# A change to a kernel

A Trainium2 kernel in Tile for eight cores. Each change is traced through the code before it is run; then its result is given, and at the end why.

## The inputs

From the reference program:

~~~python
D_MODEL = 1024
BATCH = 1
SEQ = 1024
DEPTH = 1
D_CONV = 512
CONV_K = 3
N_HEADS = 8
HEAD_DIM = 64
D_ATTN = N_HEADS * HEAD_DIM
N_IDX_HEADS = 8
IDX_DIM = 64
TOPK_MAX = 256
Q_BLOCK = 128
N_BUCKETS = 32
MAX_EXACT = 16
MAX_DISTANCE = 128
D_FF = -(-8 * D_MODEL // (3 * 256)) * 256
EPS = 1e-6
PROJ_SIZES = (
    D_CONV, D_CONV, D_CONV,
    D_ATTN, HEAD_DIM, HEAD_DIM,
    N_IDX_HEADS * IDX_DIM, IDX_DIM,
    N_IDX_HEADS,
    D_MODEL, D_MODEL,
)
N_PROJ = int(sum(PROJ_SIZES))
PROJ_SPLITS = [int(v) for v in np.cumsum(PROJ_SIZES)[:-1]]
DEPTH_2 = 2
N_A = DEPTH_2 // 2
N_B = DEPTH_2 - N_A
EXPAND = 2
A_WIDTH = EXPAND * D_MODEL
POOL_WINDOWS = (2, 4, 8, 16)
N_POOL_GROUPS = len(POOL_WINDOWS)
GROUP_WIDTH = A_WIDTH // N_POOL_GROUPS
N_HEADS_2 = D_MODEL // HEAD_DIM
N_KV_HEADS = max(1, N_HEADS_2 // 8)
GQA_GROUPS = N_HEADS_2 // N_KV_HEADS
B_WIDTH = N_HEADS_2 * HEAD_DIM
WINDOW = 128
BLOCK = 128
NEG_INF = -1e30
_drawn_inputs = setup_float32
def setup_float32(seed=0):
    out = dict(first_inputs(seed))
    for name, value in second_inputs(seed + 1).items():
        if name != "x":
            out[name + "_2"] = value
    return out
def setup_float32(seed=0):
    import zlib
    import numpy as np
    out = dict(_drawn_inputs(seed))
    spreads = {}
    factors = {'b_gate': 8.0,
     'g_ffn': 4.18,
     'g_final': 2.687,
     'norm_g_2': 4.14,
     'ada_b_2': 3.817,
     'a_scale_2': 3.036,
     'kv_norm_g_2': 8.0,
     'kv_ada_b_2': 8.0,
     'b_sinks_2': 37.023,
     'rel_bias_2': 3.197}
    for name, (base, spread) in spreads.items():
        noise = np.random.default_rng([zlib.crc32(name.encode()), seed]).standard_normal(out[name].shape)
        drawn = base * np.exp(spread * noise) if base else spread * noise
        out[name] = __import__('jax').numpy.asarray(drawn.astype(out[name].dtype))
    for name, factor in factors.items():
        out[name] = (out[name] * factor).astype(out[name].dtype)
    return out
def setup_inputs():
    return {k: jnp.asarray(v).astype(jnp.bfloat16) for k, v in setup_float32(0).items()}
~~~

## The kernel

This version passes the check below. Parts that the changes do not touch are left out, as marked.

~~~python
import math
import numpy as np
import ml_dtypes
import concourse.bass as bass
from concourse import mybir
from concourse.replica_groups import get_cc_xor_peer_info
BF = mybir.dt.bfloat16
F32 = mybir.dt.float32
H16 = mybir.dt.float16
AF = mybir.ActivationFunctionType
ALU = mybir.AluOpType
AX = mybir.AxisListType
P = 128
NEG = -1e30
ALL = ("core_a", "core_b", "hbm")
GROUPS = [list(range(8))]
def input_shard_spec():
    return {
        "x": (None, ALL, None),
        "ada_w_2": (None, None, ALL),
        "ada_b_2": (None, ALL),
        "kv_ada_w_2": (None, ALL),
        "kv_ada_b_2": (ALL,),
        "w_ffn_gate": (None, None, "hbm"),
        "w_ffn_up": (None, None, "hbm"),
        "w_ffn_down": (None, "hbm", None),
    }
def _bucket(n):
    n = np.maximum(n, 0)
    large = 16 + (np.log(np.maximum(n, 1).astype(np.float32) / np.float32(16))
                  / np.float32(math.log(8)) * np.float32(16)).astype(np.int32)
    return np.where(n < 16, n, np.minimum(large, 31)).astype(np.int64)
C_CM, C_FLAG, C_W = 0, 1024, 1036
C_BAND, C_BANDH = 0, 512
# ... lines 35 to 84 left out
N_BIS = 12
RING = 9
def kernel(tc, ins, outs):
# ... lines 88 to 95 left out
    with ExitStack() as es:
        sb = es.enter_context(tc.sbuf_pool(name="sb", bufs=1))
        wp = es.enter_context(tc.sbuf_pool(name="wp", bufs=RING))
        tmp = es.enter_context(tc.sbuf_pool(name="tmp", bufs=2))
        ps = es.enter_context(tc.psum_pool(name="ps", bufs=4))
        ps2 = es.enter_context(tc.psum_pool(name="ps2", bufs=2))
        dp = es.enter_context(tc.tile_pool(name="dp", bufs=1, space=bass.MemoryType.DRAM))
        uid = [0]
        def nm(s):
            uid[0] += 1
            return f"{s}_{uid[0]}"
        cur = [sb]
        def S(shape, dt=BF, name="t", tag=None, bufs=None):
            return cur[0].tile(shape, dt, name=nm(name), tag=tag or nm(name), bufs=bufs)
        def G(shape, dt=BF, name="t"):
            return sb.tile(shape, dt, name=nm(name), tag=nm(name))
        def T(shape, dt=BF, tag="t", bufs=None):
            return tmp.tile(shape, dt, name=nm(tag), tag=tag, bufs=bufs)
        def PS(shape, dt=F32):
            return ps.tile(shape, dt, name=nm("ps"), tag="ps")
        def PS2(shape=(P, 1024), dt=F32):
            return ps2.tile(list(shape), dt, name=nm("ps2"), tag="ps2")
        DEP = mybir.DependencyInfo(mybir.DependencyClass.Sync, mybir.DependencyReason.DATA)
        NOSYNC = mybir.DependencyInfo(mybir.DependencyClass.NoSync, mybir.DependencyReason.DATA)
        issued = []
        hold = []
        def wdma(out, in_):
            d = nc.sync.dma_start(out=out, in_=in_)
            if len(issued) >= 2:
                tc.add_manual_dep(d.ins, issued[-2].ins.name, DEP, reason="two loads in flight")
            while hold:
                tc.add_manual_dep(d.ins, getattr(hold[-1], 'ins', hold.pop()).name, DEP, reason="exchange first")
            issued.append(d)
        def W8(src2d, c0, n=512, k0=0, nk=8):
            t = wp.tile([P, nk, n], BF, name=nm("w"), tag="w")
            wdma(t[:], src2d.rearrange("(k p) f -> p k f", p=P)[:, k0:k0 + nk, c0:c0 + n])
            return t
        def W4(src2d, k0, nk=4):
            t = wp.tile([P, nk, 1024], BF, name=nm("w"), tag="w")
            wdma(t[:], src2d.rearrange("(k p) f -> p k f", p=P)[:, k0:k0 + nk, :])
            return t
        mm = nc.tensor.matmul
        V = nc.vector
        xs = G([P, 1024], BF, "xs")
        nc.sync.dma_start(out=xs[:], in_=ins["x"][0])
        st16 = G([P, 2 * P], H16, "st16")
        nc.scalar.dma_start(out=st16[:], in_=stat16[:, :])
        id16, flip16 = st16[:, 0:P], st16[:, P:2 * P]
        V1 = G([16, P], BF, "V1")
        nc.scalar.dma_start(out=V1[0:8, :], in_=ins["g_mix"][:, :].flatten().rearrange("(a p) -> a p", p=P))
        warm = G([P, 1], F32, "warm")
        V.memset(warm[:], 0.0)
        nc.scalar.activation(warm[:], warm[:], AF.Exp)
        wz16 = G([P, 512], H16, "wz16")
        V.memset(wz16[:], 0.0)
        def keep_warm(n):
            t = PS([P, 512])
            for _ in range(n):
                mm(t[:], lhsT=wz16[:, 0:P], rhs=wz16[:], start=True, stop=True)
        keep_warm(16)
        w_in = ins["w_in"][0]
        wv_ = w_in.rearrange("(k p) f -> p k f", p=P)
        w_kv1 = wp.tile([P, 8, 200], BF, name=nm("w"), tag="w")
        wdma(w_kv1[:, :, 128:200], wv_[:, :, 2688:2760])
        w_iq = W8(w_in, 2176)
        wdma(w_kv1[:, :, 0:128], wv_[:, :, 2048:2176])
        w_q = W8(w_in, 1536)
        st = G([P, 2 * P + 768], BF, "st")
        nc.sync.dma_start(out=st[:], in_=stat_tab[:, :])
        ident, flip = st[:, 0:P], st[:, P:2 * P]
        nc.sync.dma_start(out=V1[8:16, :], in_=ins["c_2"][:, :].flatten().rearrange("(a p) -> a p", p=P))
        rows = [("b_gate", ins["b_gate"], 16), ("conv_w", ins["conv_w"][0], 12),
                ("g_ffn", ins["g_ffn"], 8), ("norm_g_2", ins["norm_g_2"], 16), ("a_scale_2", ins["a_scale_2"], 16),
                ("kv_norm_g_2", ins["kv_norm_g_2"], 8), ("g_final", ins["g_final"], 8), ("final_g_2", ins["final_g_2"], 8)]
        V2 = G([92, P], BF, "V2")
# ... lines 171 to 192 left out
        VT = G([P, 92], F32, "VT")
        def vec(name, k, n=1):
            return VT[:, off[name] + k:off[name] + k + n]
        off["g_mix"], off["c_2"] = 76, 84
        ph = ExitStack()
        cur[0] = ph.enter_context(tc.sbuf_pool(name="p1", bufs=1))
        def newton(v):
            r = S([P, 1], F32, "rstd")
            w = S([P, 1], F32, "rw")
            it = S([P, 1], mybir.dt.int32, "ri")
            V.tensor_scalar(it[:], v.bitcast(mybir.dt.int32), 1, None, ALU.logical_shift_right)
            V.tensor_scalar(r[:].bitcast(mybir.dt.int32), it[:], -1.0, 1597463007.0, ALU.mult, ALU.add)
            for c in (3.0, 12.0):
                V.scalar_tensor_tensor(w[:], r[:], v, r[:], ALU.mult, ALU.mult)
                V.scalar_tensor_tensor(r[:], w[:], -c, r[:], ALU.add, ALU.mult)
            return r
        def sumsq(aps, accs):
            for a, c in zip(aps, accs):
                j = T([P, a.shape[-1]], BF, "junk")
                nc.scalar.activation(j[:], a, AF.Square, scale=0.5, accum_out=c)
        def rstd_halves(aps):
            ss = S([P, 2], F32, "ss")
            sumsq(aps, [ss[:, 0:1], ss[:, 1:2]])
            return rstd_of(ss)
        def rstd_of(ss):
            v = S([P, 1], F32, "rv")
            V.tensor_scalar(v[:], ss[:, 0:1], ss[:, 1:2], 256e-6, ALU.add, ALU.add)
            return newton(v[:])
        def halves(t):
            return [t[:, 0:512], t[:, 512:1024]]
        def cast16(src):
            xn = T([P, 1024], H16, "xn")
            for a, b in zip(halves(xn), halves(src)):
                V.tensor_copy(a, b)
            return xn
        def scaleT(xn, r):
            dg = T([P, P], H16, "dg")
            V.tensor_scalar(dg[:], id16, r[:], None, ALU.mult)
            ta, tb, tc_ = PS([P, 4, P]), PS([P, 1, P]), PS([P, 3, P])
            for k in (0, 1, 2, 3, 5, 6, 7, 4):
                t = ta[:, k, :] if k < 4 else tb[:, 0, :] if k == 4 else tc_[:, k - 5, :]
                mm(t, lhsT=xn[:, k * P:(k + 1) * P], rhs=dg[:], start=True, stop=True)
            return ta, tb, tc_
        def transpose8(src_bf):
            tp = PS([P, 8, P], H16)
            for k in range(8):
                nc.tensor.transpose(tp[:, k, :], src_bf[:, k * P:(k + 1) * P], id16)
            return tp
        def gT(tp, name, out):
            ta, tb, tc_ = tp
            V.tensor_tensor(out[:, 0:4, :], ta[:], vec(name, 0, 4).unsqueeze(2).to_broadcast([P, 4, P]), ALU.mult)
            for k in range(5, 8):
                nc.scalar.activation(out[:, k, :], tc_[:, k - 5, :], AF.Copy, scale=vec(name, k))
            V.tensor_scalar(out[:, 4, :], tb[:, 0, :], vec(name, 4), None, ALU.mult)
        def modT(tp, A, B, out):
            ta, tb, tc_ = tp
            for k in range(4):
                V.tensor_scalar(out[:, k, :], ta[:, k, :], A[:, k:k + 1], B[:, k:k + 1], ALU.mult, ALU.add)
            for k in (5, 6, 7, 4):
                t = tb[:, 0, :] if k == 4 else tc_[:, k - 5, :]
                nc.scalar.activation(out[:, k, :], t, AF.Identity, bias=B[:, k:k + 1], scale=A[:, k:k + 1])
        v1p = PS([P, 8])
        mm(v1p[:], lhsT=V1[0:8, :], rhs=st16[0:8, 0:8], start=True, stop=True)
        nc.scalar.activation(VT[:, 76:84], v1p[:], AF.Copy)
        xs16 = cast16(xs)
        rstd = rstd_halves(halves(xs))
        hT = S([P, 8, P], H16, "hT")
        gT(scaleT(xs16, rstd), "g_mix", hT)
        def dup(c):
            wd = T([P, 8, 2, 64], H16, "wd")
            V.tensor_copy(wd[:], w_kv1[:, :, c:c + 64].unsqueeze(2).to_broadcast([P, 8, 2, 64]))
            return wd
        def proj_dup(dst, wd):
            for k in range(8):
                mm(dst, lhsT=wd[:, k, :, :].rearrange("p a b -> p (a b)"), rhs=hT[:, k, :], start=k == 0, stop=k == 7)
        trig = [None]
        def gather(src, f, tag=None):
            ev = S([P, 8, f], H16, "ev", tag)
            with tc.collective(replica_groups=GROUPS, shared_outs=[ev[:]], sems=1) as cc:
                (recv,) = cc.sems
                cc.remote_dma_broadcast_einops(ev[:], src, remote_sem=recv, repeat="R p f -> S p R f")
                trig[0] = cc.last_trigger
                cc.wait_inc(recv, 16, acquire=[ev[:]])
            return ev
        def exchange(parts):
            with tc.collective(replica_groups=GROUPS, shared_outs=[d for d, _ in parts], sems=len(parts),
                               alternate_barrier_sems=True) as cc:
                for arm in tc.SwitchCoreId([mybir.EngineType.Pool], n=128):
                    pi = get_cc_xor_peer_info(arm.logical, 1, node_id_4=arm.node_id_4)
                    for sem, (d, s_) in zip(cc.sems, parts):
                        cc.remote_dma(d, s_, remote_sem=sem, pid=pi.peer_pid, routing_id=pi.peer_routing_id,
                                      dma_engine_mask=pi.peer_dma_mask)
                    n = pi.peer_dma_mask.bit_count()
                for sem, (d, _) in zip(cc.sems, parts):
                    cc.wait_inc(sem, n, acquire=[d])
        pik = S([P, P], H16, "pik")
        kk = PS([P, P])
        proj_dup(kk[:], dup(128))
        V.tensor_copy(pik[:], kk[:])
        ev_ik = gather(pik[:], P)
        hold.append(trig[0])
        trig_ik = trig[0]
        vw = PS([P, 72])
        for k in range(8):
            mm(vw[:, 64:72], lhsT=hT[:, k, :], rhs=w_kv1[:, k, 192:200], start=k == 0, stop=k == 7)
        iws = S([P, 8], F32, "iws")
        V.tensor_copy(iws[:], vw[:, 64:72])
        diw = S([P, 8, P], H16, "diw")
        for h in range(8):
            V.tensor_scalar(diw[:, h, :], id16, iws[:, h:h + 1], None, ALU.mult)
        iqT = S([P, 8, P], H16, "iqT")
        qT = S([P, 8, P], H16, "qT")
        nc.gpsimd.memset(iqT[:], 0.0)
        nc.gpsimd.memset(qT[:], 0.0)
        def projT(dst, w, sc):
            pq = PS([P, 4, P])
            for i in range(4):
                for k in range(8):
                    mm(pq[:, i, :], lhsT=w[:, k, i * P:(i + 1) * P], rhs=hT[:, k, :], start=k == 0, stop=k == 7)
            for b in range(2):
                pr = slice(b * 64, b * 64 + 64)
                d = dst[pr].rearrange("p (a b) f -> p b a f", b=2)[:, b]
                if b or dst is qT:
                    nc.scalar.activation(d, pq[pr], AF.Copy, scale=sc)
                else:
                    V.tensor_scalar(d, pq[pr], sc, None, ALU.mult)
        projT(iqT, w_iq, 1.0)
        pkv = S([P, 192], H16, "pkv")
        kk2 = PS([P, P])
        proj_dup(kk2[:], dup(0))
        vw2 = PS([P, 64])
        for k in range(8):
            mm(vw2[:], lhsT=hT[:, k, :], rhs=w_kv1[:, k, 64:128], start=k == 0, stop=k == 7)
        nc.scalar.activation(pkv[:, 0:P], kk2[:], AF.Copy)
        nc.scalar.activation(pkv[:, P:192], vw2[:], AF.Copy)
        ev_kv = gather(pkv[:], 192)
        projT(qT, w_q, 0.125)
        cvp = PS([P, 8])
        mm(cvp[:], lhsT=V1[0:16, :], rhs=st16[0:16, 8:16], start=True, stop=True)
        nc.scalar.activation(VT[:, 84:92], cvp[:], AF.Copy)
        csT = S([P, 8], H16, "csT")
        th = S([P, 8], F32, "th")
        cv = vec("c_2", 0, 8)
        nc.scalar.activation(th[:], cv, AF.Tanh, scale=0.5)
        nc.gpsimd.tensor_scalar(th[:], th[:], 1.0, 0.5, ALU.add, ALU.mult)
        nc.gpsimd.tensor_tensor(csT[:], th[:], cv, ALU.mult)
        v2p = PS([P, 76])
        mm(v2p[:], lhsT=V2[0:76, :], rhs=st16[0:76, 0:76], start=True, stop=True)
        nc.scalar.activation(VT[:, 0:76], v2p[:], AF.Copy)
        dcw = S([P, 12, P], H16, "dcw")
        for i in range(12):
            nc.gpsimd.tensor_scalar(dcw[:, i, :], id16, vec("conv_w", i), None, ALU.mult)
        rot_ik = S([P, 8, P], H16, "rot_ik")
        rot_kv = S([P, 8, 192], H16, "rot_kv")
        for j in range(8):
            idx = (pid + (j + 1)) % 8
            V.tensor_copy(rot_ik[:, j, :], ev_ik[:, bass.ds(idx, 1), :].rearrange("p a f -> p (a f)"))
        for j in range(8):
# ... lines 351 to 354 left out
        tc.add_manual_dep(d.ins, trig_ik.ins.name, DEP, reason="exchange first")
        sc_ps = PS2()
        s_sb = S([P, 1024], F32, "s_sb", "sbuf0", 1)
        ext = S([P, 4], F32, "ext")
        dpb, rlb = {}, {}
        def s_qk(i):
            hf, h = i // 8, i % 8
            pr = slice((h % 2) * 64, (h % 2) * 64 + 64)
            dpb[i] = PS([P, 512])
            mm(dpb[i][:], lhsT=iqT[:, h, :], rhs=rot_ik[:, hf * 4:(hf + 1) * 4, :], start=True, stop=True)
        def s_relu(i):
            rl = rlb[i] = T([P, 512], H16, "rl", 4)
            if i and (i % 2 == 0 or i in (11, 13)):
                nc.scalar.activation(rl[:], dpb.pop(i)[:], AF.Relu)
            else:
                V.tensor_scalar(rl[:], dpb.pop(i)[:], 0.0, None, ALU.max)
        def s_sum(i):
            hf, h = i // 8, i % 8
            cs = slice(hf * 512, (hf + 1) * 512)
            mm(sc_ps[:, cs], lhsT=diw[:, h, :], rhs=rlb.pop(i)[:], start=h == 0, stop=h == 7)
        def s_ext(hf):
            cs = slice(hf * 512, (hf + 1) * 512)
            V.tensor_tensor_reduce(s_sb[:, cs], sc_ps[:, cs], cm[:, cs], 1.0, -3e38, ALU.add, ALU.max, ext[:, hf:hf + 1])
            V.tensor_reduce(ext[:, 2 + hf:3 + hf], sc_ps[:, cs], AX.X, ALU.min)
        with tc.manual_schedule(engines={mybir.EngineType.PE, mybir.EngineType.DVE, mybir.EngineType.Activation}):
# ... lines 380 to 382 left out
                    s_relu(i)
                if i >= 3:
                    s_sum(i - 3)
                if i == 11:
                    s_ext(0)
            s_ext(1)
        r1p = PS([8, 384])
        mm(r1p[:], lhsT=rb1[:], rhs=st[0:32, 256:640], start=True, stop=True)
        r2p = PS([16, 384])
        mm(r2p[:], lhsT=rb2[:], rhs=st[0:33, 640:1024], start=True, stop=True)
        R1 = S([8, 384], H16, "R1")
        nc.scalar.activation(R1[:], r1p[:], AF.Copy)
        R2 = S([16, 384], BF, "R2")
        nc.scalar.activation(R2[:], r2p[:], AF.Copy)
        R1d = dp.tile([8, 384], H16, name="R1d", tag="R1d")
        R2d = dp.tile([16, 384], BF, name="R2d", tag="R2d")
# ... lines 399 to 403 left out
        hi = S([P, 1], F32, "hi")
        lo = S([P, 1], F32, "lo")
        V.tensor_tensor(hi[:], ext[:, 0:1], ext[:, 1:2], ALU.max)
        V.tensor_tensor(lo[:], ext[:, 2:3], ext[:, 3:4], ALU.min)
        nrm = S([P, 1], F32, "nrm")
        V.tensor_scalar(nrm[:], hi[:], lo[:], 1e-30, ALU.subtract, ALU.max)
        V.reciprocal(nrm[:], nrm[:])
        nb = S([P, 1], F32, "nb")
        V.scalar_tensor_tensor(nb[:], lo[:], -1.0, nrm[:], ALU.mult, ALU.mult)
        s16 = S([P, 1024], H16, "s16")
        nc.scalar.activation(s16[:], s_sb[:], AF.Relu, bias=nb[:], scale=nrm[:])
        sP = S([P, 1024], F32, "sP")
        nc.gpsimd.tensor_scalar(sP[:], s_sb[:], lo[:], -1.0, ALU.subtract, ALU.max)
        cjunk = S([P, 1024], BF, "cjunk")
        cnt = S([P, N_BIS], F32, "cnt")
        fail = S([P, N_BIS], F32, "fail")
        chi = S([P, 1], F32, "chi")
# ... lines 421 to 423 left out
        for i in range(N_BIS):
            step = 2.0 ** -(i + 2)
            c = cnt[:, i:i + 1]
            V.tensor_scalar(cjunk[:], s16[:], mid[:], None, ALU.is_ge, ALU.add, accum_out=c)
            V.tensor_scalar(inc[:], c, 255.5, 2.0 * step, ALU.is_ge, ALU.mult)
            V.scalar_tensor_tensor(mid[:], inc[:], 0.0 if i == N_BIS - 1 else -step, mid[:], ALU.add, ALU.add)
# ... lines 430 to 433 left out
        V.tensor_scalar(fail[:], cnt[:], 255.5, None, ALU.is_lt)
        V.tensor_tensor_reduce(fail[:], cnt[:], fail[:], 1.0, 248.0, ALU.mult, ALU.max, chi[:])
        j8 = S([P, 8], F32, "j8")
        thr = S([P, 1], F32, "thr")
        V.scalar_tensor_tensor(j8[:], flags[:, 4:12], chi[:], m8[:], ALU.is_equal, ALU.mult, accum_out=thr[:])
        V.tensor_scalar(thr[:], thr[:], flags[:, 1:2], flags[:, 2:3], ALU.mult, ALU.add)
        am = S([P, 1024], BF, "am")
        V.tensor_scalar(am[:], sP[:], thr[:], NEG, ALU.is_lt, ALU.mult)
        wc = [W8(w_in, 512 * i) for i in range(3)]
        pcv = []
        for i in range(3):
            pc = PS([P, 4, P])
            for j in range(4):
                for k in range(8):
                    mm(pc[:, j, :], lhsT=wc[i][:, k, j * P:(j + 1) * P], rhs=hT[:, k, :], start=k == 0, stop=k == 7)
            pcv.append(pc)
            if i == 0:
                cb = S([P, 4, P], F32, "cb")
                nc.scalar.activation(cb[:], pc[:], AF.Copy)
            if i == 1:
                cc_sb = S([P, 4, P], F32, "cc_sb")
                nc.scalar.activation(cc_sb[:], pc[:], AF.Copy)
        uT = S([P, 4, P + 2], H16, "uT")
        cx_sb = T([P, 4, P], F32, "mb")
        nc.scalar.activation(cx_sb[:], pcv[2][:], AF.Copy)
        nc.gpsimd.tensor_tensor(uT[:, :, 2:P + 2], cc_sb[:], cx_sb[:], ALU.mult)
        uh = S([P, 4, 2], H16, "uh")
# ... lines 461 to 463 left out
        nc.gpsimd.tensor_scalar(uT[:, :, 0:2],
                                evh[:, bass.ds(pidx, 1), :].rearrange("p a (c b) -> p (a c) b", b=2),
                                flags[:, 0:1], None, ALU.mult)
        hbg = S([P, 16], F32, "hbg")
        nc.gpsimd.tensor_scalar(hbg[:], vec("b_gate", 0, 16), 0.5, None, ALU.mult)
        gth = S([P, 16, P], H16, "gth")
        for q4 in range(4):
            wg = W8(w_in, 2760 + 512 * q4)
            pg = PS([P, 4, P])
            for j in range(4):
                for k in range(8):
                    mm_last = mm(pg[:, j, :], lhsT=wg[:, k, j * P:(j + 1) * P], rhs=hT[:, k, :], start=k == 0, stop=k == 7)
            last_gate = mm_last
            for j in range(4):
                c = q4 * 4 + j
                nc.scalar.activation(gth[:, c, :], pg[:, j, :], AF.Tanh, bias=hbg[:, c:c + 1], scale=0.5)
        mrgA = S([P, 8, P], F32, "mrgA")
        yaT = S([P, 4, P], H16, "yaT")
# ... lines 482 to 485 left out
        ADA = ((ins["ada_w_2"][0], 0, 384), (ins["ada_w_2"][1], 384, 384), (ins["kv_ada_w_2"][:, :], 768, 256))
        def conv_out():
            yc = PS([P, 4, P])
            for j in range(4):
                for kk_ in range(3):
                    mm(yc[:, j, :], lhsT=dcw[:, kk_ * 4 + j, :], rhs=uT[:, j, kk_:kk_ + P], start=kk_ == 0, stop=kk_ == 2)
            yc_sb = T([P, 4, P], F32, "mb")
            nc.scalar.activation(yc_sb[:], yc[:], AF.Copy)
            nc.gpsimd.tensor_tensor(yaT[:], yc_sb[:], cb[:], ALU.mult)
        def branch_a(hf):
            pa = PS([P, 4, P])
            for j in range(4):
                for k in range(4):
                    mm(pa[:, j, :], lhsT=wba[:, k, (hf * 4 + j) * P:(hf * 4 + j + 1) * P], rhs=yaT[:, k, :],
                       start=k == 0, stop=k == 3)
            pa_sb = T([P, 4, P], F32, "sg")
            nc.scalar.activation(pa_sb[:], pa[:], AF.Copy)
            mA = mrgA[:, hf * 4:(hf + 1) * 4, :]
            nc.gpsimd.tensor_tensor(mA, gth[:, hf * 4:(hf + 1) * 4, :], pa_sb[:], ALU.mult)
            nc.gpsimd.tensor_tensor(mA, mA, pa_sb[:], ALU.add)
        def ada_out():
            ard = dp.tile([1, 1024], F32, name="ard", tag="ard")
            aal = dp.tile([8, 1024], F32, name="aal", tag="aal")
            nc.gpsimd.dma_start(out=ard[:], in_=arow[:])
            from concourse.kernels.custom_comms.mesh import tile_mesh_allgather_device
            tile_mesh_allgather_device(tc, aal[:], ard[:], replica_groups=GROUPS)
            return aal
# ... lines 513 to 520 left out
        def qk(h):
            pr = slice((h % 2) * 64, (h % 2) * 64 + 64)
            lg = lgs[h] = PS2()
            mm(lg[:, 0:512], lhsT=qT[:, h, :], rhs=rot_kv[:, 0:4, 0:P], start=True, stop=True)
            mm(lg[:, 512:1024], lhsT=qT[:, h, :], rhs=rot_kv[:, 4:8, 0:P], start=True, stop=False)
            mm(lg[:, 768:1024], lhsT=flip16, rhs=F1[:, h, :], start=False, stop=True)
        def soft(h):
            ls = T([P, 1024], F32, "ls")
            V.tensor_tensor_reduce(ls[:], lgs.pop(h)[:], am[:], -1.0, 3e38, ALU.add, ALU.min, nmx[:, h:h + 1])
            pe = pes[h] = T([P, 1024], H16, "pe")
            nc.scalar.activation(pe[:], ls[:], AF.Exp, bias=nmx[:, h:h + 1], scale=-1.0, accum_out=esum[:, h:h + 1])
        def turn(h):
            tp = transpose8(pes.pop(h))
            pT = pTs[h] = T([P, 8, P], H16, "pT")
            V.tensor_copy(pT[:], tp[:])
        def pv(h):
            pT = pTs.pop(h)
            for j in range(8):
                mm(o_ps[:, h, :], lhsT=pT[:, j, :], rhs=rot_kv[:, j, P:192], start=j == 0, stop=j == 7)
            V.reciprocal(rs[:, h:h + 1], esum[:, h:h + 1])
            nc.scalar.activation(at[:, h * 64:(h + 1) * 64], o_ps[:, h, :], AF.Copy, scale=rs[:, h:h + 1])
        def pair(k):
            atp = PS([P, P], H16)
            nc.tensor.transpose(atp[:], at[:, k * P:(k + 1) * P], id16)
            V.tensor_copy(atT[:, k, :], atp[:])
        def ada(u):
            i, k = u // 8, u % 8
            src, c0, n = ADA[i]
            if k == 0:
                was[i] = W8(src, 0, n)
                pas[i] = PS([1, n])
                mm(pas[i][:], lhsT=one[:], rhs=abr[:, c0:c0 + n], start=True, stop=False)
            mm(pas[i][:], lhsT=csT[:, k:k + 1], rhs=was[i][:, k, :], start=False, stop=k == 7)
            if k == 7:
                nc.scalar.activation(arow[:, c0:c0 + n], pas[i][:], AF.Copy)
# ... lines 556 to 595 left out
        def rowmm(lhs_list, src2d, post):
            nk = len(lhs_list)
            for hf in range(2):
                ws = [W8(src2d, hf * 512, 512, k0, min(8, nk - k0)) for k0 in range(0, nk, 8)]
                po = PS([P, 512])
                for k in range(nk):
                    mm(po[:], lhsT=lhs_list[k], rhs=ws[k // 8][:, k % 8, :], start=k == 0, stop=k == nk - 1)
                post(hf, slice(hf * 512, (hf + 1) * 512), po)
# ... lines 604 to 622 left out
        h2T = S([P, 2, 8, P], H16, "h2T", "hA")
# ... lines 624 to 629 left out
        def gu(c, slots, pts):
            if c not in wgu:
                n = 512 if c < 8 else 384
                wg_, wu_ = W8(ins["w_ffn_gate"][0], P * c, n), W8(ins["w_ffn_up"][0], P * c, n)
                for i in range(n // P):
                    wgu[c + i] = (wg_, wu_, i * P)
            for w, pt in zip(wgu[c][0:2], pts):
                o0 = wgu[c][2]
                for k in range(8):
                    i = mm(pt, lhsT=w[:, k, o0:o0 + P], rhs=h2T[:, slots, k, :], start=k == 0, stop=k == 7)
                gu_done.append(i)
        def act(c, n, pg, pu):
            sg = T([P, 2, 2, P], F32, "sg")
            nc.scalar.activation(sg[:, 0:n], pg[:, 0:n], AF.Silu)
            act_done.append(V.tensor_tensor(fT[:, c:c + n], sg[:, 0:n], pu[:, 0:n], ALU.mult))
        early = [(PS([P, 2, 2, P]), PS([P, 2, 2, P])) for _ in range(2)]
        with tc.manual_schedule(engines={mybir.EngineType.PE}):
# ... lines 647 to 667 left out
        for l in range(2):
            v24 = G([P, 24], F32, "v24")
            nc.gpsimd.tensor_copy(v24[:].rearrange("p (s c) -> p s c", c=3), aT[:, :, 3 * l:3 * l + 3])
            A = G([P, 8], F32, "A")
# ... lines 672 to 679 left out
        nc.gpsimd.tensor_copy(a16[:], a64[:])
        def bcast(src, ident_, rows_, dt, name, tag=None, scale=1.0):
            g = S([P, 1024], dt, name, tag)
            n = src.shape[0]
            for hf in range(2):
                pb = PS([P, 512])
                for i in range(4):
                    r = rows_[hf * 4 + i]
                    mm(pb[:, i * P:(i + 1) * P], lhsT=ident_[0:n, r:r + 1].to_broadcast([n, P]), rhs=src[:], start=True, stop=True)
                nc.scalar.activation(g[:, hf * 512:(hf + 1) * 512], pb[:], AF.Copy, scale=scale)
            return g
        def gate_rows(l):
            return [8 * s_ + 3 * l + c for s_, c in ((5, 1), (5, 2), (6, 0), (6, 1), (6, 2), (7, 0), (7, 1), (7, 2))]
# ... lines 693 to 697 left out
        tc.add_manual_dep(d.ins, act_done[0].ins.name, DEP, reason="exchange first")
# ... lines 699 to 701 left out
        ss = S([P, 4], F32, "ss4")
        def pair_rows(lhs, src2d, nk, add, post, fin):
            snd, rcv = S([P, 1024], F32, "snd", "snd"), S([P, 1024], F32, "rcv", "rcv")
            ws = []
            with tc.manual_schedule(engines={mybir.EngineType.PE, mybir.EngineType.DVE, mybir.EngineType.Activation}):
                for slot in (1, 0):
# ... lines 708 to 718 left out
                    if slot:
                        exchange([(rcv[:, c], snd[:, c]) for c in (slice(0, 512), slice(512, 1024))])
                        for c in (slice(0, 512), slice(512, 1024)):
                            V.tensor_tensor(rcv[:, c], rcv[:, c], add[:, c], ALU.add)
                fin()
        haT = S([P, 8, P], H16, "haT", "hB")
        xb = S([P, 1024], F32, "xb", "res", 3)
        y16 = T([P, 1024], H16, "xn")
        def post_ffn(hf, cs, po, rcv):
            V.tensor_tensor(x2[:, cs], po[:], rcv[:, cs], ALU.add)
            V.tensor_tensor(y2[:, cs], x2[:, cs], gfin[:, cs], ALU.mult)
            sumsq([x2[:, cs], y2[:, cs]], [ss[:, hf:hf + 1], ss[:, 2 + hf:3 + hf]])
            V.tensor_copy(y16[:, cs], y2[:, cs])
        wide = []
        def norms():
            wide.append(bcast(a16, id16, gate_rows(0), H16, "gate", "gate"))
            wide.append(bcast(V2, ident, [off["final_g_2"] + i for i in range(8)], BF, "ffin"))
            keep_warm(11)
            va = S([P, 1], F32, "va")
            V.tensor_scalar(va[:], ss[:, 0:1], ss[:, 1:2], 256e-6, ALU.add, ALU.add)
            vg = S([P, 1], F32, "vg")
            V.tensor_tensor(vg[:], ss[:, 2:3], ss[:, 3:4], ALU.add)
            V.scalar_tensor_tensor(vg[:], va[:], 1e-6, vg[:], ALU.mult, ALU.add)
            rab = newton(vg[:])
            modT(scaleT(y16, rab), sA[0], sh[0], haT)
            ra = newton(va[:])
            nc.gpsimd.tensor_scalar(xb[:], y2[:], ra[:], None, ALU.mult)
        pair_rows(lambda k, slot: fT[:, k, slot, :], ins["w_ffn_down"][0], 11, x1, post_ffn, norms)
        gate0, ffin = wide
        wa_in = ins["a_w_in_2"][0]
        u = S([P, 2048], H16, "u", "m0")
        for q4 in range(4):
            w = W8(wa_in, 512 * q4)
            pu = PS([P, 512])
            for k in range(8):
                mm(pu[:], lhsT=haT[:, k, :], rhs=w[:, k, :], start=k == 0, stop=k == 7)
            V.tensor_copy(u[:, q4 * 512:(q4 + 1) * 512], pu[:])
        hal = S([P, 2048], H16, "hal", "m1")
        with tc.collective(replica_groups=GROUPS, shared_outs=[hal[:]], sems=1) as cc:
            (recv,) = cc.sems
            cc.remote_dma_broadcast_einops(hal[:], u[112:128, :], remote_sem=recv, repeat="R p f -> S (R p) f")
            cc.wait_inc(recv, 16, acquire=[hal[:]])
        szT = S([P, 16, P], H16, "szT", "m2")
        for q4 in range(4):
            w = W8(wa_in, 2048 + 512 * q4)
            pz = PS([P, 4, P])
            for j in range(4):
                for k in range(8):
                    mm(pz[:, j, :], lhsT=w[:, k, j * P:(j + 1) * P], rhs=haT[:, k, :], start=k == 0, stop=k == 7)
            nc.scalar.activation(szT[:, q4 * 4:(q4 + 1) * 4, :], pz[:], AF.Silu)
        nc.scalar.activation(warm[:], szT[:, 15, 0:1], AF.Exp)
        pT = S([P, 16, P], H16, "poolT", "m3")
        mAT = S([P, 16, P], H16, "mAT", "fT")
        for g in range(4):
            pp = PS([P, 4, P])
            for j in range(4):
                c = (g * 4 + j) * P
                mm(pp[:, j, :], lhsT=u[:, c:c + P], rhs=ct16[:, C_BAND + g * P:C_BAND + (g + 1) * P], start=True, stop=False)
                mm(pp[:, j, :], lhsT=hal[:, c:c + P], rhs=ct16[:, C_BANDH + g * P:C_BANDH + (g + 1) * P], start=False, stop=True)
            V.tensor_copy(pT[:, g * 4:(g + 1) * 4, :], pp[:])
        for g in range(4):
            if g % 2 == 0:
                wg_ = wp.tile([P, 8, 512], BF, name=nm("w"), tag="w")
# ... lines 782 to 791 left out
        def post_pool(hf, cs, po):
            t3 = T([P, 512], F32, "sg")
            V.tensor_tensor(t3[:], po[:], gate0[:, cs], ALU.mult)
            V.tensor_tensor(x3[:, cs], t3[:], xb[:, cs], ALU.add)
            sumsq([x3[:, cs]], [ss3[:, hf:hf + 1]])
            V.tensor_copy(x316[:, cs], x3[:, cs])
        ss3 = S([P, 2], F32, "ss3")
        hkT = S([P, 8, P], H16, "hkT", "hA")
        hbT = S([P, 8, P], H16, "hbT", "hB")
        x316 = T([P, 1024], H16, "xn")
        with tc.manual_schedule(engines={mybir.EngineType.PE, mybir.EngineType.DVE, mybir.EngineType.Activation}):
            rowmm([mAT[:, k, :] for k in range(16)], ins["a_w_out_2"][0], post_pool)
            gate1 = bcast(a16, id16, gate_rows(1), H16, "gate", "gate", 0.5)
            keep_warm(12)
            rc = rstd_of(ss3)
            tp = scaleT(x316, rc)
            modT(tp, Akv, vkv, hkT)
            modT(tp, sA[1], sh[1], hbT)
        wkv = W8(ins["w_kv_2"][:, :], 0, 256)
        wkd = S([P, 8, 2, 2, 64], H16, "wkd", "m1")
        for kv in range(2):
            V.tensor_copy(wkd[:, :, kv, :, :], wkv[:, :, kv * 64:(kv + 1) * 64].unsqueeze(2).to_broadcast([P, 8, 2, 64]))
        pk = PS([P, 3, P])
        for kv in range(2):
            for k in range(8):
                mm(pk[:, kv, :], lhsT=wkd[:, k, kv, :, :].rearrange("p a b -> p (a b)"), rhs=hkT[:, k, :],
                   start=k == 0, stop=k == 7)
        for k in range(8):
            mm(pk[:, 2, :], lhsT=hkT[:, k, :], rhs=wkv[:, k, P:256], start=k == 0, stop=k == 7)
        pay2 = S([P, 3, P], H16, "pay2")
        V.tensor_copy(pay2[:], pk[:])
        ev2 = gather(pay2[:].rearrange("p a b -> p (a b)"), 384, "fT")
        cat = S([P, 3, 2, P], H16, "cat")
        nc.gpsimd.tensor_copy(cat[:, :, 1, :], pay2[:])
        V.tensor_copy(cat[:, :, 0, :], ev2[:, bass.ds(pidx, 1), :].rearrange("p o (a b) -> p (o a) b", a=3))
        wb = ins["b_w_in_2"][0]
        qbT = S([P, 8, P], H16, "qbT", "m2")
        for hf in range(2):
            w = W8(wb, hf * 512)
            pq = PS([P, 4, P])
            for j in range(4):
                for k in range(8):
                    mm(pq[:, j, :], lhsT=w[:, k, j * P:(j + 1) * P], rhs=hbT[:, k, :], start=k == 0, stop=k == 7)
            nc.scalar.activation(qbT[:, hf * 4:(hf + 1) * 4, :], pq[:], AF.Copy, scale=0.125)
        zr = S([P, 1024], F32, "zr", "m0")
        wz = [W8(wb, 1024 + hf * 512) for hf in range(2)]
        pzs = {}
        def b_z(u):
            hf, k = u // 8, u % 8
            if k == 0:
                pzs[hf] = PS([P, 512])
            pz = pzs[hf]
            mm(pz[:], lhsT=hbT[:, k, :], rhs=wz[hf][:, k, :], start=k == 0, stop=k == 7)
            if k == 7:
                cs = slice(hf * 512, (hf + 1) * 512)
                thz = T([P, 512], F32, "sg")
                nc.scalar.activation(thz[:], pz[:], AF.Tanh, scale=0.5)
                return lambda: V.scalar_tensor_tensor(zr[:, cs], thz[:], 1.0, pz[:], ALU.add, ALU.mult)
# ... lines 850 to 862 left out
        def bank16(i, half):
            return tp_all[:, i].rearrange("p a b c -> p (a b c)").bitcast(H16)[:, half * 512:half * 512 + 512]
        def head(un):
            kv, i = un // 4, un % 4
            return kv, kv * 8 + (i // 2) * 4 + i % 2, slice(un * 2, un * 2 + 2)
        def b_qk(un):
            kv, h0, _ = head(un)
            lg = lgb[un] = PS([P, 2, 256])
            mm(lg[:], lhsT=flip, rhs=F2[:, h0:h0 + 3:2, :], start=True, stop=False)
            pr = slice((un % 2) * 64, (un % 2) * 64 + 64)
            for i in range(2):
                mm(lg[:, i, :], lhsT=qbT[pr, h0 // 2 + i, :], rhs=cat[pr, kv, :, :], start=False, stop=i == 1)
        def b_soft(un):
            _, _, hs = head(un)
            lg = lgb.pop(un)
            V.tensor_reduce(mx[:, hs], lg[:], AX.X, ALU.max, negate=True)
            V.tensor_tensor(mx[:, hs], mx[:, hs], nsn[:, hs], ALU.min)
            pe = peb[un] = T([P, 2, 256], H16, "pe")
            for i in range(2):
                c = un * 2 + i
                nc.scalar.activation(pe[:, i, :], lg[:, i, :], AF.Exp, bias=mx[:, c:c + 1], accum_out=es2[:, c:c + 1])
        def b_turn(un):
            pe = peb.pop(un)
            tpp = bank16(un % 2, 0).rearrange("p (a b c) -> p a b c", a=2, b=2)
            for i in range(2):
                for blk in range(2):
                    nc.tensor.transpose(tpp[:, i, blk, :], pe[:, i, blk * P:(blk + 1) * P], id16)
            pT2 = ptb[un] = T([P, 2, 2, P], H16, "pT")
            V.tensor_copy(pT2[:], tpp)
        def b_pv(un):
            kv, h0, _ = head(un)
            pT2 = ptb.pop(un)
            for i in range(2):
                for blk in range(2):
                    mm(ov_all[:, h0 + 2 * i, :], lhsT=pT2[:, i, blk, :], rhs=cat[:, 2, blk, kv * 64:(kv + 1) * 64],
                       start=blk == 0, stop=blk == 1)
        def b_den(kv, e):
            hs = slice(kv * 8, kv * 8 + 8)
            e.tensor_tensor(den[:, hs], snf[:, hs], mx[:, hs], ALU.add)
            nc.scalar.activation(den[:, hs], den[:, hs], AF.Exp)
            e.tensor_tensor(den[:, hs], es2[:, hs], den[:, hs], ALU.add)
        def b_zr(kv, e):
            cs = slice(kv * 512, (kv + 1) * 512)
            hs = slice(kv * 8, kv * 8 + 8)
            rden = S([P, 8], F32, "rden")
            V.reciprocal(rden[:].rearrange("p (g i b) -> p g b i", b=2, i=2),
                         den[:, hs].rearrange("p (g b i) -> p g b i", b=2, i=2))
            z8 = zr[:, cs].rearrange("p (h d) -> p h d", h=8)
            e.tensor_tensor(z8, z8, rden[:].unsqueeze(2).to_broadcast([P, 8, 64]), ALU.mult)
        def b_out(kv):
            on16 = T([P, 512], H16, "on16")
            V.tensor_tensor(on16[:].rearrange("p (h d) -> p h d", h=8), ov_all[:, kv * 8:kv * 8 + 8, :],
                            zr[:, kv * 512:(kv + 1) * 512].rearrange("p (h d) -> p h d", h=8), ALU.mult)
            return on16
        def b_outT(kv, on16):
            otp = bank16(kv, 1).rearrange("p (a b) -> p a b", a=4)
            for k in range(4):
                nc.tensor.transpose(otp[:, k, :], on16[:, k * P:(k + 1) * P], id16)
            V.tensor_copy(onT[:, kv * 4:kv * 4 + 4, :], otp)
        wob, pob = [], []
        def b_wout(kv):
            for hf in range(2):
                if kv == 0:
                    wob.append(W8(ins["b_w_out_2"][0], hf * 512))
                    pob.append(PS([P, 512]))
                for k in range(kv * 4, kv * 4 + 4):
                    mm(pob[hf][:], lhsT=onT[:, k, :], rhs=wob[hf][:, k, :], start=k == 0, stop=k == 7)
        hold.append(trig[0])
        with tc.manual_schedule(engines={mybir.EngineType.PE, mybir.EngineType.DVE, mybir.EngineType.Activation}):
# ... lines 932 to 936 left out
            for un in range(8):
# ... lines 938 to 946 left out
                if un == 4:
                    b_den(0, nc.gpsimd)
                if un == 5:
                    b_zr(0, nc.gpsimd)
                if un + 3 < 8:
                    b_qk(un + 3)
                b_pv(un)
                if un in (3, 5):
                    todo.pop(0)()
                if un == 6:
                    b_den(1, nc.gpsimd)
                    on16s[0] = b_out(0)
            b_outT(0, on16s[0])
# ... lines 960 to 980 left out
        ev3 = [wp.tile([P, 7, 512], BF, name=nm("w"), tag="w") for _ in range(2)]
# ... lines 982 to 1002 left out
~~~

## The check

Each version is built for the chip and then run in the instruction-level simulator with its race detector on. The run must end, and the outputs must be finite and agree with the reference within bounds. A version can fail by a data race, a semaphore race, a deadlock, NaN or inf, wrong values, a read of memory that it has not written, or a refusal by the build. The simulator fills memory that was never written with NaN and refuses most reads of bytes that still belong to an earlier tile. Tile gives a tile its slot at its first write; tiles of one tag take their slots in the order in which the code first writes them, while other ready work may be reordered; a deadlock over slots is found when the kernel is built.

## Change 1, to the kernel above

~~~diff
--- before.py
+++ after.py
@@ -101,6 +101,7 @@
         ps2 = es.enter_context(tc.psum_pool(name="ps2", bufs=2))
         dp = es.enter_context(tc.tile_pool(name="dp", bufs=1, space=bass.MemoryType.DRAM))
         uid = [0]
+        KO = (0, 5, 1, 6, 2, 7, 3, 4)
         def nm(s):
             uid[0] += 1
             return f"{s}_{uid[0]}"
@@ -152,7 +153,7 @@
             t = PS([P, 512])
             for _ in range(n):
                 mm(t[:], lhsT=wz16[:, 0:P], rhs=wz16[:], start=True, stop=True)
-        keep_warm(16)
+        keep_warm(14)
         w_in = ins["w_in"][0]
         wv_ = w_in.rearrange("(k p) f -> p k f", p=P)
         w_kv1 = wp.tile([P, 8, 200], BF, name=nm("w"), tag="w")
@@ -263,8 +264,8 @@
             V.tensor_copy(wd[:], w_kv1[:, :, c:c + 64].unsqueeze(2).to_broadcast([P, 8, 2, 64]))
             return wd
         def proj_dup(dst, wd):
-            for k in range(8):
-                mm(dst, lhsT=wd[:, k, :, :].rearrange("p a b -> p (a b)"), rhs=hT[:, k, :], start=k == 0, stop=k == 7)
+            for k in KO:
+                mm(dst, lhsT=wd[:, k, :, :].rearrange("p a b -> p (a b)"), rhs=hT[:, k, :], start=k == KO[0], stop=k == KO[-1])
         trig = [None]
         def gather(src, f, tag=None):
             ev = S([P, 8, f], H16, "ev", tag)
@@ -293,8 +294,8 @@
         hold.append(trig[0])
         trig_ik = trig[0]
         vw = PS([P, 72])
-        for k in range(8):
-            mm(vw[:, 64:72], lhsT=hT[:, k, :], rhs=w_kv1[:, k, 192:200], start=k == 0, stop=k == 7)
+        for k in KO:
+            mm(vw[:, 64:72], lhsT=hT[:, k, :], rhs=w_kv1[:, k, 192:200], start=k == KO[0], stop=k == KO[-1])
         iws = S([P, 8], F32, "iws")
         V.tensor_copy(iws[:], vw[:, 64:72])
         diw = S([P, 8, P], H16, "diw")
@@ -307,8 +308,8 @@
         def projT(dst, w, sc):
             pq = PS([P, 4, P])
             for i in range(4):
-                for k in range(8):
-                    mm(pq[:, i, :], lhsT=w[:, k, i * P:(i + 1) * P], rhs=hT[:, k, :], start=k == 0, stop=k == 7)
+                for k in KO:
+                    mm(pq[:, i, :], lhsT=w[:, k, i * P:(i + 1) * P], rhs=hT[:, k, :], start=k == KO[0], stop=k == KO[-1])
             for b in range(2):
                 pr = slice(b * 64, b * 64 + 64)
                 d = dst[pr].rearrange("p (a b) f -> p b a f", b=2)[:, b]
@@ -321,27 +322,12 @@
         kk2 = PS([P, P])
         proj_dup(kk2[:], dup(0))
         vw2 = PS([P, 64])
-        for k in range(8):
-            mm(vw2[:], lhsT=hT[:, k, :], rhs=w_kv1[:, k, 64:128], start=k == 0, stop=k == 7)
+        for k in KO:
+            mm(vw2[:], lhsT=hT[:, k, :], rhs=w_kv1[:, k, 64:128], start=k == KO[0], stop=k == KO[-1])
         nc.scalar.activation(pkv[:, 0:P], kk2[:], AF.Copy)
         nc.scalar.activation(pkv[:, P:192], vw2[:], AF.Copy)
         ev_kv = gather(pkv[:], 192)
         projT(qT, w_q, 0.125)
-        cvp = PS([P, 8])
-        mm(cvp[:], lhsT=V1[0:16, :], rhs=st16[0:16, 8:16], start=True, stop=True)
-        nc.scalar.activation(VT[:, 84:92], cvp[:], AF.Copy)
-        csT = S([P, 8], H16, "csT")
-        th = S([P, 8], F32, "th")
-        cv = vec("c_2", 0, 8)
-        nc.scalar.activation(th[:], cv, AF.Tanh, scale=0.5)
-        nc.gpsimd.tensor_scalar(th[:], th[:], 1.0, 0.5, ALU.add, ALU.mult)
-        nc.gpsimd.tensor_tensor(csT[:], th[:], cv, ALU.mult)
-        v2p = PS([P, 76])
-        mm(v2p[:], lhsT=V2[0:76, :], rhs=st16[0:76, 0:76], start=True, stop=True)
-        nc.scalar.activation(VT[:, 0:76], v2p[:], AF.Copy)
-        dcw = S([P, 12, P], H16, "dcw")
-        for i in range(12):
-            nc.gpsimd.tensor_scalar(dcw[:, i, :], id16, vec("conv_w", i), None, ALU.mult)
         rot_ik = S([P, 8, P], H16, "rot_ik")
         rot_kv = S([P, 8, 192], H16, "rot_kv")
         for j in range(8):
@@ -386,6 +372,21 @@
                 if i == 11:
                     s_ext(0)
             s_ext(1)
+        cvp = PS([P, 8])
+        mm(cvp[:], lhsT=V1[0:16, :], rhs=st16[0:16, 8:16], start=True, stop=True)
+        nc.scalar.activation(VT[:, 84:92], cvp[:], AF.Copy)
+        csT = S([P, 8], H16, "csT")
+        th = S([P, 8], F32, "th")
+        cv = vec("c_2", 0, 8)
+        nc.scalar.activation(th[:], cv, AF.Tanh, scale=0.5)
+        nc.gpsimd.tensor_scalar(th[:], th[:], 1.0, 0.5, ALU.add, ALU.mult)
+        nc.gpsimd.tensor_tensor(csT[:], th[:], cv, ALU.mult)
+        v2p = PS([P, 76])
+        mm(v2p[:], lhsT=V2[0:76, :], rhs=st16[0:76, 0:76], start=True, stop=True)
+        nc.scalar.activation(VT[:, 0:76], v2p[:], AF.Copy)
+        dcw = S([P, 12, P], H16, "dcw")
+        for i in range(12):
+            nc.gpsimd.tensor_scalar(dcw[:, i, :], id16, vec("conv_w", i), None, ALU.mult)
         r1p = PS([8, 384])
         mm(r1p[:], lhsT=rb1[:], rhs=st[0:32, 256:640], start=True, stop=True)
         r2p = PS([16, 384])
@@ -411,7 +412,10 @@
         nb = S([P, 1], F32, "nb")
         V.scalar_tensor_tensor(nb[:], lo[:], -1.0, nrm[:], ALU.mult, ALU.mult)
         s16 = S([P, 1024], H16, "s16")
-        nc.scalar.activation(s16[:], s_sb[:], AF.Relu, bias=nb[:], scale=nrm[:])
+        nc.scalar.activation(s16[:, 0:512], s_sb[:, 0:512], AF.Relu, bias=nb[:], scale=nrm[:])
+        sc2 = T([P, 1024], F32, "ls")
+        V.tensor_scalar(sc2[:, 0:512], s_sb[:, 512:1024], lo[:], lo[:], ALU.max, ALU.subtract)
+        V.tensor_scalar(s16[:, 512:1024], sc2[:, 0:512], nrm[:], None, ALU.mult)
         sP = S([P, 1024], F32, "sP")
         nc.gpsimd.tensor_scalar(sP[:], s_sb[:], lo[:], -1.0, ALU.subtract, ALU.max)
         cjunk = S([P, 1024], BF, "cjunk")
@@ -444,8 +448,8 @@
         for i in range(3):
             pc = PS([P, 4, P])
             for j in range(4):
-                for k in range(8):
-                    mm(pc[:, j, :], lhsT=wc[i][:, k, j * P:(j + 1) * P], rhs=hT[:, k, :], start=k == 0, stop=k == 7)
+                for k in KO:
+                    mm(pc[:, j, :], lhsT=wc[i][:, k, j * P:(j + 1) * P], rhs=hT[:, k, :], start=k == KO[0], stop=k == KO[-1])
             pcv.append(pc)
             if i == 0:
                 cb = S([P, 4, P], F32, "cb")
@@ -471,8 +475,8 @@
             wg = W8(w_in, 2760 + 512 * q4)
             pg = PS([P, 4, P])
             for j in range(4):
-                for k in range(8):
-                    mm_last = mm(pg[:, j, :], lhsT=wg[:, k, j * P:(j + 1) * P], rhs=hT[:, k, :], start=k == 0, stop=k == 7)
+                for k in KO:
+                    mm_last = mm(pg[:, j, :], lhsT=wg[:, k, j * P:(j + 1) * P], rhs=hT[:, k, :], start=k == KO[0], stop=k == KO[-1])
             last_gate = mm_last
             for j in range(4):
                 c = q4 * 4 + j
@@ -635,8 +639,8 @@
                     wgu[c + i] = (wg_, wu_, i * P)
             for w, pt in zip(wgu[c][0:2], pts):
                 o0 = wgu[c][2]
-                for k in range(8):
-                    i = mm(pt, lhsT=w[:, k, o0:o0 + P], rhs=h2T[:, slots, k, :], start=k == 0, stop=k == 7)
+                for k in KO:
+                    i = mm(pt, lhsT=w[:, k, o0:o0 + P], rhs=h2T[:, slots, k, :], start=k == KO[0], stop=k == KO[-1])
                 gu_done.append(i)
         def act(c, n, pg, pu):
             sg = T([P, 2, 2, P], F32, "sg")
@@ -731,9 +735,9 @@
             V.tensor_copy(y16[:, cs], y2[:, cs])
         wide = []
         def norms():
+            keep_warm(5)
             wide.append(bcast(a16, id16, gate_rows(0), H16, "gate", "gate"))
             wide.append(bcast(V2, ident, [off["final_g_2"] + i for i in range(8)], BF, "ffin"))
-            keep_warm(11)
             va = S([P, 1], F32, "va")
             V.tensor_scalar(va[:], ss[:, 0:1], ss[:, 1:2], 256e-6, ALU.add, ALU.add)
             vg = S([P, 1], F32, "vg")
@@ -750,8 +754,8 @@
         for q4 in range(4):
             w = W8(wa_in, 512 * q4)
             pu = PS([P, 512])
-            for k in range(8):
-                mm(pu[:], lhsT=haT[:, k, :], rhs=w[:, k, :], start=k == 0, stop=k == 7)
+            for k in KO:
+                mm(pu[:], lhsT=haT[:, k, :], rhs=w[:, k, :], start=k == KO[0], stop=k == KO[-1])
             V.tensor_copy(u[:, q4 * 512:(q4 + 1) * 512], pu[:])
         hal = S([P, 2048], H16, "hal", "m1")
         with tc.collective(replica_groups=GROUPS, shared_outs=[hal[:]], sems=1) as cc:
@@ -763,8 +767,8 @@
             w = W8(wa_in, 2048 + 512 * q4)
             pz = PS([P, 4, P])
             for j in range(4):
-                for k in range(8):
-                    mm(pz[:, j, :], lhsT=w[:, k, j * P:(j + 1) * P], rhs=haT[:, k, :], start=k == 0, stop=k == 7)
+                for k in KO:
+                    mm(pz[:, j, :], lhsT=w[:, k, j * P:(j + 1) * P], rhs=haT[:, k, :], start=k == KO[0], stop=k == KO[-1])
             nc.scalar.activation(szT[:, q4 * 4:(q4 + 1) * 4, :], pz[:], AF.Silu)
         nc.scalar.activation(warm[:], szT[:, 15, 0:1], AF.Exp)
         pT = S([P, 16, P], H16, "poolT", "m3")
@@ -813,11 +817,11 @@
             V.tensor_copy(wkd[:, :, kv, :, :], wkv[:, :, kv * 64:(kv + 1) * 64].unsqueeze(2).to_broadcast([P, 8, 2, 64]))
         pk = PS([P, 3, P])
         for kv in range(2):
-            for k in range(8):
+            for k in KO:
                 mm(pk[:, kv, :], lhsT=wkd[:, k, kv, :, :].rearrange("p a b -> p (a b)"), rhs=hkT[:, k, :],
-                   start=k == 0, stop=k == 7)
-        for k in range(8):
-            mm(pk[:, 2, :], lhsT=hkT[:, k, :], rhs=wkv[:, k, P:256], start=k == 0, stop=k == 7)
+                   start=k == KO[0], stop=k == KO[-1])
+        for k in KO:
+            mm(pk[:, 2, :], lhsT=hkT[:, k, :], rhs=wkv[:, k, P:256], start=k == KO[0], stop=k == KO[-1])
         pay2 = S([P, 3, P], H16, "pay2")
         V.tensor_copy(pay2[:], pk[:])
         ev2 = gather(pay2[:].rearrange("p a b -> p (a b)"), 384, "fT")
@@ -830,8 +834,8 @@
             w = W8(wb, hf * 512)
             pq = PS([P, 4, P])
             for j in range(4):
-                for k in range(8):
-                    mm(pq[:, j, :], lhsT=w[:, k, j * P:(j + 1) * P], rhs=hbT[:, k, :], start=k == 0, stop=k == 7)
+                for k in KO:
+                    mm(pq[:, j, :], lhsT=w[:, k, j * P:(j + 1) * P], rhs=hbT[:, k, :], start=k == KO[0], stop=k == KO[-1])
             nc.scalar.activation(qbT[:, hf * 4:(hf + 1) * 4, :], pq[:], AF.Copy, scale=0.125)
         zr = S([P, 1024], F32, "zr", "m0")
         wz = [W8(wb, 1024 + hf * 512) for hf in range(2)]
@@ -950,6 +954,8 @@
                     b_zr(0, nc.gpsimd)
                 if un + 3 < 8:
                     b_qk(un + 3)
+                if un >= 6:
+                    keep_warm(3)
                 b_pv(un)
                 if un in (3, 5):
                     todo.pop(0)()
~~~

### Trace

1. The diff, in order.
 - `KO = (0, 5, 1, 6, 2, 7, 3, 4)` is a new closure name, set before `nm`.
 - `keep_warm(16)` becomes 14: fewer writes to one `ps` tile.
 - `proj_dup`, `vw`, `projT`, `vw2`, `pc`, `pg`, `gu`, `pu`, `pz`, `pk`, `pq` walk k in `KO`, with start on `KO[0]` and stop on `KO[-1]`.
 - The block `cvp`, `csT`, `th`, `v2p`, `VT[:, 0:76]`, `dcw` moves behind the score schedule. It touches two `ps` tiles, `VT`, and three unique-tag tiles.
 - `s16` is split: ACT writes columns 0:512, DVE writes 512:1024 through `sc2` (tag "ls", pool `tmp`).
 - In `norms`, `keep_warm(11)` after the two `bcast` calls becomes `keep_warm(5)` before them.
 - In the `un` loop, `keep_warm(3)` is added for un 6 and 7, before `b_pv`.

2. `KO`: does it name every chunk once, and do the flags sit on the first and last matmul issued? The trips are 0, 5, 1, 6, 2, 7, 3, 4, which are eight distinct values. First trip: k = 0, `start=k == KO[0]` is true. Middle trip: k = 6, both flags false. Last trip: k = 4, `stop=k == KO[-1]` is true. In the old order k = 7 closed the group; now it is the sixth trip with stop false. Each converted loop replaces both flags, so no group has a stale `k == 7`.

3. Several groups share a bank: `pq[:, i, :]` for i 0..3, and `pk[:, 0..2, :]`. Could a later start disturb an earlier sum? The Trainium skill states on its PSUM page that a first matmul clears bits over the whole bank and quadrants but leaves data. In `projT` the k loop is inside the i loop, so group i has issued its k = 4 matmul before group i + 1 issues k = 0, and matmuls complete in program order. Each column range is finished before the next clear; the data stays. In `pk` the two kv groups finish before the `pk[:, 2, :]` group starts. `vw[:, 64:72]` is one group in its own tile.

4. Operands under the new order: weights and activations are indexed with the same k on both sides, for example `lhsT=w[:, k, i * P:(i + 1) * P], rhs=hT[:, k, :]`. `hT` chunk 5 is written by `gT` on ACT and chunk 4 last on DVE; Tile orders each read after its writer. Can a manual PE order now wait for something later on PE? In `gu` all eight trips of one group are issued together, so every chunk of `h2T` was needed before the next PE instruction in the old order too; the reordering inside the group adds no new prerequisite to what follows. The loop variable `i` in `gu` remains the matmul, appended to `gu_done`. The sums are fp32 and only their rounding order moves.

5. Moved block: does anything between the old and new places read `VT[:, 0:76]`, `VT[:, 84:92]`, `csT` or `dcw`? Printed lines in that span include `rot_ik` copies, `s_qk`, `s_relu`, `s_sum`, `s_ext`; they use `iqT`, `rot_ik`, `diw`, `cm`, `ext` and others, none of these four. The printed readers outside the block are `hbg` (`vec("b_gate", 0, 16)`), `conv_out` (`dcw`), and `ada` (`csT`), all after the new place. `gT` uses `g_mix`, columns 76:84, written by the separate `v1p` line that stays. Lines 351 to 354, 380 to 382 and 399 to 403 are left out; nothing is assumed about them.

6. Does the move alter slots or waits? `cvp` and `v2p` are each written once and read once by an ACT copy. They are now first written after the sixteen `dpb` tiles and before `r1p` and `r2p`. Each `dpb` is consumed by its `s_relu` inside the schedule, so the four `ps` slots drain before the block. No `wait_inc`, semaphore or manual dependency lay in the removed text. GpSimd operands are `th`, `cv`, `csT`, `id16`, `VT` and `dcw`, all SBUF. The PSUM reads remain with ACT.

7. The `s16` split, by value. Old: relu(s·nrm − lo·nrm). New upper half: `V.tensor_scalar(sc2[:, 0:512], s_sb[:, 512:1024], lo[:], lo[:], ALU.max, ALU.subtract)` gives max(s, lo) − lo, then the product with `nrm`. For a masked s near −1e30: max gives lo, the difference is 0, so 0, as relu gave. For s = hi: (hi − lo)·nrm, about 1. No overflow to inf appears, since the max comes before the multiplication. `lo` comes from unmasked `sc_ps` minima and `nrm` divides by max(hi − lo, 1e-30).

8. Does mixing two formulas spoil the top-256 selection? Two equal scores in different halves may differ by fp32 rounding, about 1e-7 of a unit range, and then are rounded to fp16. A difference matters only where it crosses an fp16 rounding edge right at `mid`. The final cut is `V.tensor_scalar(am[:], sP[:], thr[:], NEG, ALU.is_lt, ALU.mult)`, on fp32 `sP`, computed by one formula over all 1024 columns. `m8` is built in lines 430 to 433, left out. The remaining exposure is a rare swap of near-equal keys, small in the output.

9. The split, by hazard. `sc2[:, 0:512]` is written before it is read, and columns 512:1024 of `sc2` are neither written nor read. Both scalars are `[P, 1]` fp32, so they share a dtype as the Trainium skill's scalar-operand rule for the Vector engine asks; all inputs start at partition 0. `s16[:, 0:512]` and `s16[:, 512:1024]` are disjoint and together cover what `cjunk` reads by `s16[:]`. The same-engine reads of `sc2` directly after its write need a wait on the chip; Tile tracks that tile dependency. The fp16 result carries no accumulator.

10. Tag "ls": `soft(h)` uses `[P, 1024]` F32 with two buffers, the same shape, so no growth. `sc2` is the first tile of the tag, its last reader is the second DVE line, and `soft(0)` needs `am`, which comes through `cnt` from `s16`. The slot is free long before any `soft` tile needs it.

11. `norms`: is a `ps` slot available for the earlier `keep_warm(5)`? `fin()` follows `post_ffn`, whose DVE reads of `po` precede it. The `rowmm`-like halves take one `po` tile each, against four slots; lines 708 to 718 of `pair_rows` are left out. The `keep_warm` tile has no reader, so it frees after its fifth matmul. Then four `pb` tiles drain by ACT copies, then the three of `scaleT`. Total tiles stay eight, with one of them earlier; `wz16` is a persistent `G` tile set by `V.memset`.

12. `un` loop: which `ps` tiles are held when `keep_warm(3)` runs? At un = 5, `un + 3 < 8` fails, so the last `b_qk` is un 7, issued at trip 4. At trip 6 `lgb[7]` may still be held; its reader is ACT/DVE work that needs no later PE instruction. The `pz` tiles wait for `V.scalar_tensor_tensor(zr[:, cs]...)` closures, popped at un 3 and 5, before trip 6; where they are appended is left out. `pob` tiles come in `b_wout(0)`, which needs `onT` from `b_outT(0)` after the loop. Thus at most two slots of four, those of `lgb[7]` and one `pz`, are held at trip 6 and none at trip 7. `ov_all` and `tp_all` are allocated in left-out lines, but the new tile takes its own slot and two live tiles never share a bank, so the open `b_pv` sums are not cleared: `keep_warm` is also issued before the group starts.

13. Weighing: the added memory is nil, no semaphore changes, and every moved value has its printed readers later. The riskiest new access is the DVE write of `s16[:, 512:1024]` by a different formula, closed by the clamp `ALU.max, ALU.subtract` for masked entries and by the final cut on `sP`. Next is the slot for `keep_warm` at un 6, closed by the pops at un 3 and 5 and the last `b_qk` at trip 4. The forecast is that the version passes; residual risk is a slot deadlock or a value shift hidden in unseen lines.

Verdict before the run: it passes the check (chance of passing: 88 in 100).

### Result

The version passed the check.

## Why change 1 passed

A near version produced NaN or inf:

~~~text
concourse.bass_interp.WorkerFailure: Worker process crashed during simulation: 1 (exit code 1), 2 (exit code 1), 3 (exit code 1), 4 (exit code 1), 5 (exit code 1), 6 (exit code 1), 7 (exit code 1), 8 (exit code 1)
Worker 1 raised bass_rust.NonfiniteError: s16_141_519 has 122816 nonfinite elements, 93.701171875%
(The other workers' errors are in this exception's `raised`, and on stderr.)
~~~

From that version to this one:

~~~diff
--- before.py
+++ after.py
@@ -413,6 +413,8 @@
         V.scalar_tensor_tensor(nb[:], lo[:], -1.0, nrm[:], ALU.mult, ALU.mult)
         s16 = S([P, 1024], H16, "s16")
-        nc.scalar.activation(s16[:, 0:512], s_sb[:, 0:512], AF.Identity, bias=nb[:], scale=nrm[:])
-        V.tensor_scalar(s16[:, 512:1024], s_sb[:, 512:1024], lo[:], nrm[:], ALU.subtract, ALU.mult)
+        nc.scalar.activation(s16[:, 0:512], s_sb[:, 0:512], AF.Relu, bias=nb[:], scale=nrm[:])
+        sc2 = T([P, 1024], F32, "ls")
+        V.tensor_scalar(sc2[:, 0:512], s_sb[:, 512:1024], lo[:], lo[:], ALU.max, ALU.subtract)
+        V.tensor_scalar(s16[:, 512:1024], sc2[:, 0:512], nrm[:], None, ALU.mult)
         sP = S([P, 1024], F32, "sP")
         nc.gpsimd.tensor_scalar(sP[:], s_sb[:], lo[:], -1.0, ALU.subtract, ALU.max)
@@ -953,4 +955,6 @@
                 if un + 3 < 8:
                     b_qk(un + 3)
+                if un >= 6:
+                    keep_warm(3)
                 b_pv(un)
                 if un in (3, 5):
~~~

The place most likely to break is the half of `s16` that moved to the vector engine. `s_ext` adds `cm` to the scores, and masked columns of `s_sb` should end near `NEG = -1e30`; the lines that fill `cm` are left out, but `V.tensor_scalar` with `lo[:]` below and the count in the message fit that value. `lo` is the minimum of unmasked `sc_ps`, so the affine map sends a masked entry to a huge negative number, and `s16` is `H16`, which cannot hold it.

The line that keeps it right is `V.tensor_scalar(sc2[:, 0:512], s_sb[:, 512:1024], lo[:], lo[:], ALU.max, ALU.subtract)`: the maximum comes first, in an F32 tile, so masked entries give exactly 0 before the multiply and the fp16 store. In the other half `AF.Relu` does the same.

The near version used `AF.Identity` and `ALU.subtract, ALU.mult` straight into `s16`. Its message names `s16_141_519` with 122816 nonfinite elements, 93.701171875%. That share of 131072 elements shows that both halves held nonfinite elements when the check ran: one half alone could reach only 50%. The 8256 finite elements are 128·129/2, the size of one causal triangle, so the count fits every masked entry of a first block of rows. The message does not say whether elements not yet written are in the count; that both halves overflow follows from the code. The deciding rule, that nonfinite elements in `s16` stop the run, comes from the message; the fp16 overflow follows from the code.

On a chip. No chip run of this version is shown, and a pass in the simulator leaves that open.

The trace in hindsight. The forecast was right. Step 7 decided it: masked entries become 0 by the maximum before the product, which is what the near version lacked. Its "No overflow to inf appears" is right, though it did not name the fp16 range of `s16` as the limit.

The count in step 11, "Total tiles stay eight", holds: one `keep_warm` tile, two `bcast` calls with two `pb` tiles each and three in `scaleT` make 1 + 4 + 3 = 8. 

Steps 5, 8, 11 and 12 rested partly on left-out lines (351 to 354, `m8`, `pair_rows`, where the `pz` closures are appended). The pass settles the doubts about slots in steps 11 and 12 and about selection in step 8.

To carry over. When a clamping activation that feeds an fp16 tile is split or moved to another engine, check that inputs masked near -1e30 are still clamped in fp32 before the fp16 store, in every part.
